# A change to a kernel

A Trainium2 kernel in raw Bass. Each change is traced through the code before it is run; then its result is given, and at the end why.

## The inputs

From the reference program:

~~~python
D_MODEL = 1024
BATCH = 1
SEQ = 1024
DEPTH = 2
N_EVEN = (DEPTH + 1) // 2
N_ODD = DEPTH // 2
DN_ALPHA = (2.0 * DEPTH) ** 0.25
DN_BETA = (8.0 * DEPTH) ** -0.25
RNN_WIDTH = D_MODEL // 2
RNN_HEADS = 8
RNN_HEAD_DIM = RNN_WIDTH // RNN_HEADS
CONV_WIDTH = 4
RG_C = 8.0
MLA_HEADS = 8
MLA_NOPE = 64
MLA_ROPE = 32
MLA_V = 64
MLA_Q_RANK = D_MODEL // 4
MLA_KV_RANK = D_MODEL // 8
MLA_WIDTH = MLA_HEADS * MLA_V
ROPE_THETA = 10000.0
Q_BLOCK = 128
AB_WIDTH = RNN_WIDTH + MLA_WIDTH
AB_IN = RNN_WIDTH + AB_WIDTH + MLA_Q_RANK + MLA_KV_RANK + MLA_ROPE
SSD_INNER = 2 * D_MODEL
SSD_HEAD_DIM = 64
SSD_HEADS = SSD_INNER // SSD_HEAD_DIM
SSD_GROUPS = 4
SSD_STATE = 128
SSD_CHUNK = 128
SSD_CONV_DIM = SSD_INNER + 2 * SSD_GROUPS * SSD_STATE
SSD_IN = SSD_INNER + SSD_CONV_DIM + SSD_HEADS
DEPTH_2 = 1
MIX_WIDTH = D_MODEL
ATTN_WIDTH = MIX_WIDTH // 2
SSM_WIDTH = MIX_WIDTH - ATTN_WIDTH
HEAD_DIM = 64
N_HEADS = ATTN_WIDTH // HEAD_DIM
BLOCK = 128
SSM_GROUP = 16
D_FF = 2816
def setup_inputs(seed=0):
    out = dict(first_inputs(seed))
    for name, value in second_inputs(seed + 1).items():
        if name != "x":
            out[name + "_2"] = value
    return out
def setup_inputs(seed=0):
    import zlib
    import numpy as np
    out = dict(_drawn_inputs(seed))
    spreads = {}
    factors = {'ab_conv_b': 2.693,
     'ab_gate_a_b': 8.0,
     'ab_gate_x_b': 8.0,
     'mla_q_norm': 8.0,
     'mla_kv_norm': 8.0,
     'ssd_conv_b': 4.148,
     'a_re_2': 200.0,
     'b_glu_2': 23.167,
     'ffn2_post_g_2': 3.542,
     'a_im_2': 33.296,
     'log_dt_2': 37.944,
     'b_re_2': 45.32,
     'b_im_2': 46.936,
     'c_re_2': 45.472,
     'c_im_2': 46.256}
    for name, (base, spread) in spreads.items():
        noise = np.random.default_rng([zlib.crc32(name.encode()), seed]).standard_normal(out[name].shape)
        drawn = base * np.exp(spread * noise) if base else spread * noise
        out[name] = __import__('jax').numpy.asarray(drawn.astype(out[name].dtype))
    for name, factor in factors.items():
        out[name] = (out[name] * factor).astype(out[name].dtype)
    return out
~~~

## The kernel

This version passes the check below. Parts that the changes do not touch are left out, as marked.

~~~python
import math
from contextlib import ExitStack
import numpy as np
import concourse.bass as bass
from concourse import mybir
F32 = mybir.dt.float32
F32R = mybir.dt.float32r
I32 = mybir.dt.int32
ALU = mybir.AluOpType
ACT = mybir.ActivationFunctionType
P = 128
SEQ = 1024
# ... lines 13 to 15 left out
HALF = 512
# ... lines 17 to 22 left out
SSD_INNER, SSD_HEADS, SSD_GROUPS, SSD_P = 2048, 32, 4, 64
# ... lines 24 to 35 left out
B_IN = 0
B_OUT = B_IN + 16
B_DT = B_OUT + KT
B_SSD = B_DT + 1
SSD_BLOCKS = 18
B_FFN1 = B_SSD + SSD_GROUPS * SSD_BLOCKS
SSD_AHEAD = 3
# ... lines 43 to 52 left out
SSD_OUT = frozenset(b for (_, kind, _), b in SSD_AT.items() if kind == "out")
# ... lines 54 to 56 left out
MIX_HEAD = 6
B_MIX = B_FFN1 + FFN_BLOCKS
B_GLU = B_MIX + 16 + MIX_HEAD
B_MIXOUT = B_GLU + 4
# ... lines 61 to 64 left out
    at = 0
# ... lines 66 to 95 left out
def _build(nc, ctx, ins, out):
# ... lines 97 to 102 left out
    def at(name, kib, shape, dt=F32):
        return nc.alloc_sbuf_tensor_at(name, shape, dt, offset=base + int(kib * 1024))
    WS = at("WS", 0, [P, 2, 1024])
    WH = at("WH", 8, [P, 2, 1024], F32R)
# ... lines 107 to 112 stand in the diff
    VT = at("VT", 26.5, [P, VEC_COLS])
    SM = at("SM", 28.25, [P, 320])
    EP = at("EP", 29.65625, [P, 24])
    EDX = at("EDX", 29.75, [P, TT, SSD_HEADS])
# ... lines 117 to 144 left out
    YFIRST = at("YFIRST", 29.75, [P, HALF])
# ... lines 146 to 204 left out
    ZH = at("ZH", 160, [P, 4, SEQ], F32R)
    ZF = at("ZF", 96, [P, 4, SEQ])
    ZL = at("ZL", 112, [P, 4, SEQ], F32R)
# ... lines 208 to 211 left out
    SQPS = [None] + [at(f"SQP{u}", 156 if u == 2 else 192, [P, 2, HALF]) for u in (1, 2, 3)]
    RPS = [None] + [at(f"RP{u}", 188 if u == 2 else 196, [P, 2, HALF]) for u in (1, 2, 3)]
    SQQ = [at("SQQ0", 204, [P, HALF]), at("SQQ1", 29.75, [P, HALF])]
# ... lines 215 to 217 left out
    P1S, U3S, S1F, S2F = (at(n, 16 + 2 * k, [P, HALF]) for k, n in enumerate(("P1S", "U3S", "S1F", "S2F")))
    U2S, S3F = (at(n, 60 + 2 * k, [P, HALF]) for k, n in enumerate(("U2S", "S3F")))
    PH = at("PH", 32, [P, 7, HALF], F32R)
    PL = at("PL", 46, [P, 7, HALF], F32R)
    TQH = at("TQH", 128, [P, 16, HALF], F32R)
    TQL = at("TQL", 160, [P, 16, HALF], F32R)
    XLF = at("XLF", 96, [P, KT, SEQ])
    TQF = at("TQF", 160, [P, 16, HALF])
    GB = at("GB", 192, [P, 4, HALF])
    PS = [ctx.enter_context(nc.psum_tensor(f"PS{k}", [P, 1024], F32)) for k in range(2)]
    PA = ctx.enter_context(nc.psum_tensor("PA", [P, 1024], F32))
    PB = ctx.enter_context(nc.psum_tensor("PB", [P, 1024], F32))
    XRES = nc.dram_tensor("x_residual", [KT, P, SEQ], F32, kind="Internal").ap()
    HID_D = nc.dram_tensor("ffn_hidden", [2 * FT, P, HALF], F32, kind="Internal").ap()
# ... lines 232 to 243 left out
    def load_block(sp, b, src, cols=1024, i=None, per=0, kt=KT, view=None):
# ... lines 245 to 247 left out
        for dst, part in (view(WS[:, s]) if view else [(WS[:, s, 0:cols].rearrange("p (k c) -> p k c", k=kt), src)]):
# ... lines 249 to 264 left out
    LO_H, HI_H = slice(0, HALF), slice(HALF, SEQ)
    KR_BLOCK = B_IN + 15
    KR_DMAS = 8
    def load_count(b, i=None, per=0):
        n = 16 * (b // 2 + 1)
# ... lines 270 to 275 stand in the diff
        s, n = b % 2, times(b, i, per)
        ks = range(kt) if ks is None else ks
        if ks[0] == 0:
            pe.wait_ge(W_LO[s], n)
            if i is not None or n > 1:
                pe.wait_ge(PS_READ[s], n - 1)
        for k in ks:
            if after:
                after(k)
            terms = [(WH, hi), (WH, lo), (WL, hi)]
            for j, (w, x) in enumerate(terms):
                for c in ([half(0), half(1)] if h is None else [half(h)]):
                    last = nc.tensor.matmul(PS[s][0:width, c], w[:, s, k * width:(k + 1) * width], x[:, k, c],
                                            start=(k == 0 and j == 0), stop=(k == kt - 1 and j == 2))
        if ks[-1] == kt - 1:
            last.then_inc(BLOCK_DONE[s], 1)
    SQ, SUMMED, RSTD = (sem(n) for n in ("squares", "squares_summed", "rstd"))
    MROW = sem("mean_row_sums")
    NORM = {}
    at_sq = at_root = 0
    for name, kts in (("q", 2), ("kv", 1), ("ln1", 16), ("g0", 4), ("g1", 4), ("g2", 4), ("g3", 4), ("ln2", 16)):
        NORM[name] = (at_root, at_sq, kts)
        at_sq += kts
        at_root += 2 if kts == 16 else 1
    def norm_squares(act, name, x, wait=None, i=None, bufs=T):
        turn, sq0, kts = NORM[name]
# ... lines 302 to 308 left out
    def norm_rstd(act, steps, name, n, eps, i=None, bufs=T):
        turn, sq0, kts = NORM[name]
        act.wait_ge(SUMMED, sq0 + kts + (0 if i is None else i * kts))
        steps.link(nc.scalar.activation(bufs[0][:], PA[:], ACT.Ln, bias=EP[:, eps:eps + 1], scale=1.0 / n))
        nc.scalar.activation(bufs[1][:], bufs[0][:], ACT.Exp, scale=-0.5).then_inc(RSTD, 1)
    def norm_rows(pe, name, i=None, bufs=T):
        turn, sq0, kts = NORM[name]
        d_sq = 0 if i is None else i * kts
        for k in range(kts):
            pe.wait_ge(SQ, sq0 + k + 1 + d_sq)
            for h in range(2):
                last = nc.tensor.matmul(PA[:, h * HALF:(h + 1) * HALF], ONES[:], bufs[k % 2][:, h * HALF:(h + 1) * HALF],
# ... lines 321 to 326 left out
    def const_pool(pool, st):
# ... lines 328 to 330 left out
        st(ms(ONES[:], 1.0))
# ... lines 332 to 339 left out
        st(sel(out=GT[:], in_=ONES[:], compare_op=ALU.is_gt, fill=0.0, base=0, pattern=[[-1, P]], channel_multiplier=1))
        st(sel(out=LE[:], in_=ONES[:], compare_op=ALU.is_ge, fill=0.0, base=0, pattern=[[1, P]], channel_multiplier=-1))
# ... lines 342 to 351 left out
    def vec_loads():
# ... lines 353 to 366 left out
        for name, src in (("dtb", "ssd_dt_bias"), ("alog", "ssd_a_log"), ("ssd_d", "ssd_d")):
            yield vec(name, 0, SSD_HEADS), ins[src].broadcast_to([P, SSD_HEADS])
    def vecs_sync(eng, n0, n1):
        if n0 == 0:
            eng.dma_start(POSI[NOPE:NOPE + ROPE, :], ins["positions"].broadcast_to([ROPE, SEQ])).then_inc(VECS1, 16)
# ... lines 372 to 382 left out
    PAB = (PA, PB)
# ... lines 384 to 386 left out
    X_PS = (PA, PB, PS[0], PS[1], PA, PB, PA, PB)
# ... lines 388 to 398 left out
    def x_products(pe, j, h):
        if h == 0:
            pe.wait_ge(W_LO[j], 1)
        for k in range(KT):
            for i, (w, x) in enumerate(((WH, XH), (WH, XL), (WL, XH))):
                last = nc.tensor.matmul(PS[j][:, half(h)], w[:, j, k * P:(k + 1) * P], x[:, k, half(h)],
# ... lines 405 to 495 left out
        load_block(sp, KR_BLOCK, None, view=kr_view)
    def rope_tensor(pe):
# ... lines 498 to 501 left out
        nc.tensor.matmul(PB[:, 1:2], SM[0:1, P:2 * P], ONES[0:1, 0:1], start=True, stop=True).then_inc(ROPE_F, 1)
# ... lines 503 to 542 left out
    def in1_tensor(pe):
        for j in range(16):
# ... lines 545 to 550 left out
            if j == 9:
                pe.wait_ge(RG_SCALAR, rg_gated(1))
                norm_rows(pe, "q", bufs=LB)
            if j == 11:
                pe.wait_ge(RSTD, 1)
                norm_rows(pe, "kv", bufs=LB)
    def in1_scalar(act, st):
        for j in range(16):
            b = B_IN + j
            if 7 <= j < 15:
# ... lines 561 to 563 left out
                nc.scalar.activation(G[:, j - 7], PS[b % 2][:], ACT.Silu).then_inc(PS_READ[b % 2], 1)
            if j == 15:
# ... lines 566 to 568 left out
                nc.scalar.activation(T[2][RR], PS[b % 2][RS_], ACT.Copy).then_inc(SMALL_A, 1)
# ... lines 570 to 588 left out
    def in1_vector(dve, st):
        dve.wait_ge(VECS1, N_VECS1)
        for j in range(16):
# ... lines 592 to 596 left out
            elif j < 7:
                nc.vector.tensor_copy(Y[:, j], PS[b % 2][:]).then_inc(PS_READ[b % 2], 1)
# ... lines 599 to 620 left out
    RGP, RG_SCALAR, RG_VECTOR = (sem(n) for n in ("rg_products", "rg_by_scalar", "rg_by_vector"))
    def rg_gated(t):
        return 10 * (t // 2) + 2 * (t % 2) + 2
# ... lines 624 to 638 left out
    def rg_tensor(pe, t):
# ... lines 640 to 644 left out
        elif t == 2:
            pe.wait_ge(RSTD, 2)
        else:
            pe.wait_ge(RG_SCALAR, rg_gated(t - 1))
# ... lines 649 to 653 left out
    def rg_gates(act, t):
        if t == 2:
            act.wait_ge(RG_VECTOR, 4)
        for k, (dst, b) in enumerate(((RGR, "ga_b"), (RGI, "gx_b"))):
            act.wait_ge(RGP, 2 * t + k + 1)
            nc.scalar.activation(dst[:, t % 2], PAB[k][:], ACT.Sigmoid, bias=vec(b, t)).then_inc(RG_SCALAR, 1)
    def rg_decay(act, t):
# ... lines 661 to 663 left out
        act.wait_ge(RG_SCALAR, rg_gated(t))
        nc.scalar.activation(RGAA[:, t % 2], RGR[:, t % 2], ACT.Exp, scale=c).then_inc(RG_SCALAR, 1)
        act.wait_ge(RG_SCALAR, rg_decayed(t) - 1)
        nc.scalar.activation(RGR[:, t % 2], RGR[:, t % 2], ACT.Tanh, scale=c).then_inc(RG_SCALAR, 1)
    def rg_roots(act, t0):
        for t in (t0, t0 + 1):
            act.wait_ge(RG_VECTOR, 4 * (t // 2) + t % 2 + 1)
            nc.scalar.activation(RGR[:, t % 2], RGR[:, t % 2], ACT.Sqrt, scale=-1.0).then_inc(RG_SCALAR, 1)
    def rg_inputs(dve, st, t):
        v, j = nc.vector, t % 2
        dve.wait_ge(RG_SCALAR, rg_decayed(t))
# ... lines 675 to 677 left out
    def rg_scan(dve, st, t0):
        v = nc.vector
        for t in (t0, t0 + 1):
            dve.wait_ge(RG_SCALAR, rg_rooted(t))
            st.link(v.tensor_tensor(RGI[:, t % 2], RGI[:, t % 2], RGR[:, t % 2], ALU.mult))
            v.tensor_tensor_scan(Y[:, t], RGAA[:, t % 2], RGI[:, t % 2], 0.0, ALU.mult, ALU.add).then_inc(RG_VECTOR, 1)
    class Attention:
# ... lines 685 to 832 left out
        def read_out(self, dve, v):
# ... lines 834 to 836 left out
            src = PB[:, HALF:]
# ... lines 838 to 845 left out
        def norm_vector(self, dve, p, part):
# ... lines 847 to 854 left out
            src, d, r = self.first(p) if h == 0 else self.dst(p, 1), self.dst(p, h), PB[:, 0:HALF]
# ... lines 856 to 877 left out
    def q_norm_vector(dve, st):
# ... lines 879 to 881 left out
        dve.wait_ge(RSTD, 1)
        for k in range(2):
            nc.vector.scalar_tensor_tensor(Y[:, 4 + k], Y[:, 4 + k], vec("qn", k), LB[1][:], ALU.mult, ALU.mult).then_inc(QN, 1)
    def kv_norm_vector(dve, st):
        dve.wait_ge(RSTD, 2)
        nc.vector.scalar_tensor_tensor(Y[:, 6], Y[:, 6], vec("kvn"), LB[1][:], ALU.mult, ALU.mult).then_inc(QN, 1)
    def mla_loads(sp, st):
# ... lines 889 to 891 left out
        sp.wait_ge(PS_READ[KR_BLOCK % 2], times(KR_BLOCK))
# ... lines 893 to 911 left out
    def chunk_bank(i, c):
        return PB[:, LO_H] if i else (PS[0][:, LO_H], PS[0][:, HI_H], PS[1][:, LO_H], PS[1][:, HI_H], PB[:, LO_H], PB[:, HI_H])[c]
# ... lines 914 to 916 left out
    def project(pe, i, c):
        bank, order = chunk_bank(i, c), chunk_order(i)
# ... lines 919 to 930 left out
        if c < 4:
            pe.wait_ge(WQL[c // 2], 64 * i + 64)
            for kt in range(2):
                last = nc.tensor.matmul(bank, WUQ[:, c // 2, kt], Y[:, 4 + kt, h], start=(kt == 0), stop=(kt == 1))
        else:
            for s in range(2):
                pe.wait_ge(WQL[s], 64 * i + 64)
            last = nc.tensor.matmul(bank, WK[:].rearrange("p s c -> p (s c)"), Y[:, 6, h], start=True, stop=True)
        last.then_inc(QKP, 1)
    def project_scalar(act, i, c):
        bank, h, t = chunk_bank(i, c), half(c % 2), (i + 1) % 2
        act.wait_ge(QKP, 6 * i + chunk_order(i).index(c) + 1)
        if c < 4:
            nc.scalar.activation(QT[t][0:NOPE, c // 2, h], bank[0:NOPE], ACT.Copy)
            nc.scalar.activation(RTMP[RR, c // 2, h], bank[RS_], ACT.Copy).then_inc(QKC, 1)
        else:
            nc.scalar.activation(KTT[t][0:NOPE, 0, h], bank[0:NOPE], ACT.Copy)
            nc.scalar.activation(KTT[t][0:NOPE, 1, h], bank[NOPE:P], ACT.Copy).then_inc(QKC, 1)
    def project_vector(dve, st, i, c):
# ... lines 950 to 952 left out
        bank, h, t, s = chunk_bank(i, c), half(c % 2), (i + 1) % 2, c // 2
        dve.wait_ge(QKC, 6 * i + chunk_order(i).index(c) + 1)
        st(tt(QT[t][RR, s, h], bank[RR], COS[RR, h], ALU.mult))
# ... lines 956 to 967 left out
    def mla_beside_scalar(act, v):
        for _, i, c in mla_chunks(v):
            project_scalar(act, i, c)
    def mla_between(dve, st, v):
        if v < 4 * TT:
            for _, i, c in mla_chunks(v):
# ... lines 974 to 977 left out
    mla.before_norm = mla_before_norm
    mla.ready, mla.beside, mla.beside_scalar, mla.between = mla_ready, mla_beside, mla_beside_scalar, mla_between
    def mla_tensor(pe):
        pe.wait_ge(QN, 3)
# ... lines 982 to 987 stand in the diff
        for t in range(TT):
            if t >= 2:
                pe.wait_ge(VCOP, t - 1)
            nc.tensor.matmul(PA[:, half(t % 2)].rearrange("p (h c) -> p h c", h=MLA_HEADS), Y[:, 6, t * P:(t + 1) * P],
# ... lines 992 to 998 left out
    def mla_scalar(act):
# ... lines 1000 to 1002 left out
        for t in range(TT):
            act.wait_ge(VPROD, t + 1)
            nc.scalar.activation(VTOK[:, t], PA[:, half(t % 2)], ACT.Copy).then_inc(VCOP, 1)
        mla.scalar(act, 0, 4 * TT)
    def mla_vector(dve, st):
        v = nc.vector
        dve.wait_ge(PS_READ[KR_BLOCK % 2], times(KR_BLOCK))
# ... lines 1010 to 1042 left out
        for k in range(KT):
            act.wait_ge(GHI, k + 1)
            nc.scalar.activation(HH[:, k], T[k % 2][:], ACT.Copy).then_inc(XHI, 1)
    w_ab_out = ins["ab_w_out"][0].rearrange("(k p) c -> p k c", p=P)
    def out1_sync(sp):
# ... lines 1048 to 1053 stand in the diff
        for m in range(KT):
            b = b0 + m
            dve.wait_ge(BLOCK_DONE[b % 2], times(b))
            nc.vector.tensor_tensor(ACC[:, m], ACC[:, m], PS[b % 2][:], ALU.add).then_inc(PS_READ[b % 2], 1)
            if m == KT - 1:
# ... lines 1059 to 1074 left out
    def ln_vector(dve, st, turn, name, g, split):
# ... lines 1076 to 1081 left out
        for h in range(2):
            c = half(h)
            dve.wait_ge(RSTD, NORM[name][0] + h + 1)
# ... lines 1085 to 1092 left out
        if split:
            for k in range(KT):
                if k == 0:
                    dve.wait_ge(X_OK, 4 * KT)
# ... lines 1097 to 1102 stand in the diff
        for h in range(2):
            for k in range(KT):
                pe.wait_ge(SQ, sq0 + KT * h + k + 1)
                nc.tensor.matmul(PA[:, half(h)], ONES[:], SQB[:, k, half(h)], start=(k == 0), stop=(k == KT - 1)).then_inc(SUMMED, 1)
# ... lines 1107 to 1109 left out
    def ln_rstd(act, st, name, h):
        c = half(h)
        act.wait_ge(SUMMED, NORM[name][1] + KT * (h + 1))
        st.link(nc.scalar.activation(T[0][:, c], PA[:, c], ACT.Ln, bias=EP[:, EPS5:EPS5 + 1], scale=1.0 / D))
        nc.scalar.activation(T[1][:, c], T[0][:, c], ACT.Exp, scale=-0.5).then_inc(RSTD, 1)
# ... lines 1115 to 1140 left out
    def dt_sync(sp):
        load_block(sp, B_DT, w_ssd[:, :, SSD_INNER + SSD_CONV:], cols=KT * SSD_HEADS)
    def row_products(pe, b, k, h, width, last):
        s = b % 2
        for j, (w, x) in enumerate(((WH, XH), (WH, XL), (WL, XH))):
            i_ = nc.tensor.matmul(PS[s][0:width, half(h)], w[:, s, k * width:(k + 1) * width], x[:, k, half(h)],
                                  start=(k == 0 and j == 0), stop=(k == KT - 1 and j == 2))
        if last:
            i_.then_inc(BLOCK_DONE[s], 1)
    def dt_tensor(pe, part):
        if part == 0:
            first = SSD_AT[0, "in", 0]
# ... lines 1153 to 1158 stand in the diff
                    if k < KT:
                        pe.wait_ge(X_OK, 2 * KT + KT * h + k + 1)
                        row_products(pe, B_DT, k, h, SSD_HEADS, h == 1 and k == KT - 1)
                    if k >= late:
                        row_products(pe, first, k - late, h, P, h == 1 and k - late == KT - 1)
        elif part == 1:
            pe.wait_ge(PS_READ[B_DT % 2], times(B_DT))
            for t in range(TT):
                last = nc.tensor.transpose(PB[:, t * SSD_HEADS:(t + 1) * SSD_HEADS], DTR[0:SSD_HEADS, t * P:(t + 1) * P],
# ... lines 1168 to 1173 stand in the diff
            nc.tensor.matmul(PA[:, HALF:HALF + N_DT], GT[:], adt, start=True, stop=True)
            nc.tensor.matmul(PB[:, 0:N_DT], ONES[:], adt, start=True, stop=True)
            for a in range(2):
                last = nc.tensor.matmul(PB[:, HALF + a * P:HALF + (a + 1) * P], adt[:, a * P:(a + 1) * P], LE[:], start=True, stop=True)
            last.then_inc(DTP, 1)
    def dt_vector(dve, st, part):
# ... lines 1180 to 1182 left out
        if part == 0:
            dve.wait_ge(BLOCK_DONE[B_DT % 2], times(B_DT))
            v.tensor_copy(DTR[0:SSD_HEADS], PS[B_DT % 2][0:SSD_HEADS]).then_inc(PS_READ[B_DT % 2], 1)
            split_lo(dve, B_DT + 2, cols=cols_of(B_DT + 2))
        elif part == 1:
            dve.wait_ge(DTT_T, 1)
            st.link(v.tensor_tensor(DTT[:], PB[:, 0:N_DT].rearrange("p (t c) -> p t c", t=TT),
                                    vec("dtb", 0, 32).unsqueeze(1).broadcast_to([P, TT, SSD_HEADS]), ALU.add))
# ... lines 1191 to 1193 left out
        elif part == 2:
# ... lines 1195 to 1200 left out
            v.scalar_tensor_tensor(ADT[:], DTT[:], -1.0, vec("alog", 0, 32).unsqueeze(1).broadcast_to([P, TT, SSD_HEADS]),
                                   ALU.mult, ALU.mult).then_inc(SMALL_V, 1)
        else:
            dve.wait_ge(SMALL_A, DTD)
            st(v.tensor_tensor(EDX[:], EDX[:], DTT[:], ALU.mult))
            st.link(v.scalar_tensor_tensor(flat(NCS), PA[:, 0:N_DT], -1.0, s, ALU.mult, ALU.add))
            v.tensor_copy(EP[:, 3:4], EP[:, 0:1]).then_inc(SMALL_V, 1)
    def dt_scalar(act, part):
        if part == 0:
            split_hi(act, B_DT + 2, cols=cols_of(B_DT + 2))
# ... lines 1211 to 1215 left out
        else:
# ... lines 1217 to 1219 left out
            nc.scalar.activation(CSROW[:].rearrange("p a l -> p (a l)"), PB[:, HALF:HALF + 2 * P], ACT.Copy).then_inc(SMALL_A, 1)
            for dst, src in ((ECS, PA[:, 0:N_DT]), (EDX, PA[:, HALF:HALF + N_DT]), (CDEC, PB[:, 0:N_DT])):
# ... lines 1222 to 1226 left out
    (SSILU, STURN, SCOPY, SCB, SDEC, SMR, SYO, SYD, SST, SXDD, SSK, SPREV, SYT_OK,
     SYTURN, SGATED, SNS, SYGH, SYGL, CS_OUT) = (sem("ssd_" + n) for n in (
# ... lines 1229 to 1239 left out
    def of_group(t, g, c):
        return t[:, c, g * HPG:(g + 1) * HPG].unsqueeze(2).broadcast_to([P, HPG, SSD_P])
    heads = lambda t: t.rearrange("p (h c) -> p h c", h=HPG)
    def ssd_load(sp, g, kind, j):
        b = SSD_AT[g, kind, j]
        if kind == "out":
            src = w_ssd_out[g * GW:(g + 1) * GW, j * P:(j + 1) * P].rearrange("(k p) c -> p k c", p=P)
            load_block(sp, b, src, cols=512, kt=4)
# ... lines 1248 to 1255 left out
    def ssd_load_sums(sp, g, c):
# ... lines 1257 to 1265 left out
        src = CS_D[r:r + HPG, :].rearrange("h l -> (h l)").unsqueeze(0).broadcast_to([P, HPG * P])
        sp.dma_start(DEC[n % 2][:].rearrange("p h l -> p (h l)"), src).then_inc(CS_IN[n % 2], 16)
    def ssd_sync(sp):
        for j in range(SSD_AHEAD):
            ssd_load(sp, 0, "in", j)
        for g in range(SSD_GROUPS):
            after = ([(g + 1, "in", j) for j in range(SSD_AHEAD)] if g + 1 < SSD_GROUPS else []) + [(g, "out", m) for m in range(KT)]
# ... lines 1273 to 1280 left out
            for c in range(2, TT):
                ssd_load_sums(sp, g, c)
                if c % 2 == 0:
                    ssd_load(sp, *after[c // 2 - 1])
            for what in after[3:]:
                ssd_load(sp, *what)
    def cols_of(b):
        return 512 if b in SSD_OUT or B_GLU <= b < B_MIXOUT else 1024
    def ssd_tensor(pe):
# ... lines 1290 to 1294 left out
        for g in range(SSD_GROUPS):
# ... lines 1296 to 1309 left out
                ssd_turn_back(pe, g, f)
            if ahead:
                ssd_in(pe, g + 1, 0, range(4, KT))
            pe.wait_ge(SGATED, 4 * g + 3)
            norm_rows(pe, f"g{g}")
# ... lines 1315 to 1320 stand in the diff
    def ssd_in(pe, g, j, ks=None):
        block_products(pe, SSD_AT[g, "in", j], XH, XL, ks=ks)
    def ssd_gate_part(pe, g, n):
        block_products(pe, SSD_AT[g, "z", n // 2], XH, XL, ks=range(4 * (n % 2), 4 * (n % 2) + 4))
# ... lines 1325 to 1334 left out
    def ssd_turn_back(pe, g, f):
        if f == 0:
            pe.wait_ge(SYT_OK, TT * g + TT)
        if f >= 2:
            pe.wait_ge(SGATED, 4 * g + f - 1)
# ... lines 1340 to 1342 left out
    def ssd_scan_tensor(pe, g):
        pe.wait_ge(SCOPY, 5 * g + 5)
        pe.wait_ge(SSILU, 6 * g + 6)
        for c in range(TT):
# ... lines 1347 to 1351 left out
            if c:
                pe.wait_ge(SPREV, 7 * g + c)
                nc.tensor.matmul(PA[:, 0:GW], CT[:, tok], PREV[:], start=True, stop=True).then_inc(SYO, 1)
            if c < TT - 1:
# ... lines 1356 to 1361 stand in the diff
            for h in range(HPG):
                last = nc.tensor.matmul(PB[:, HALF + h * SSD_P:HALF + (h + 1) * SSD_P], DEC[n % 2][:, h],
                                        XTOK[:, c, h * SSD_P:(h + 1) * SSD_P], start=True, stop=True)
            last.then_inc(SYD, 1)
    def ssd_scalar(act, st):
# ... lines 1367 to 1372 left out
        for g in range(SSD_GROUPS):
# ... lines 1374 to 1383 left out
            for c in range(TT):
                if c < TT - 1:
                    ssd_decay(act, g, c + 1)
                if c % 2 == 0:
                    b = SSD_AT[g, "z", c // 2]
                    act.wait_ge(BLOCK_DONE[b % 2], times(b))
                    nc.scalar.activation(ZT[:, c // 2], PS[b % 2][:], ACT.Silu).then_inc(PS_READ[b % 2], 1)
                    split_hi(act, b + 2, cols=cols_of(b + 2))
            norm_squares(act, f"g{g}", lambda k: ZT[:, k], wait=lambda k: act.wait_ge(SGATED, 4 * g + k + 1))
# ... lines 1393 to 1425 left out
    def ssd_vector(dve, st):
# ... lines 1427 to 1434 left out
        for g in range(SSD_GROUPS):
# ... lines 1436 to 1438 left out
            for c in range(TT):
# ... lines 1440 to 1442 left out
                v.tensor_tensor(DEC[n % 2][:], DEC[n % 2][:], PB[:, 0:P].unsqueeze(1).broadcast_to([P, HPG, P]),
                                ALU.mult).then_inc(SMR, 1)
                if c:
                    ssd_add_diagonal(dve, g, c - 1)
                    dve.wait_ge(SYO, 7 * g + c)
                    st.link(v.tensor_tensor(heads(YOS[:]), heads(PA[:, 0:GW]), of_group(ECS, g, c), ALU.mult))
                if c < TT - 1:
                    dve.wait_ge(SST, 7 * g + c + 1)
                    if c == 0:
                        v.tensor_copy(PREV[:], PA[:, HALF:HALF + GW]).then_inc(SPREV, 1)
                    else:
                        dve.wait_ge(SPSC, 6 * g + c)
                        v.tensor_tensor(PREV[:], PREV[:], PA[:, HALF:HALF + GW], ALU.add).then_inc(SPREV, 1)
# ... lines 1456 to 1462 left out
            for f in range(4):
                dve.wait_ge(SYTURN, 4 * g + f + 1)
                v.tensor_tensor(ZT[:, f], ZT[:, f], PAB[f % 2][:], ALU.mult).then_inc(SGATED, 1)
            if ahead:
                ssd_conv(dve, st, g + 1, 0)
            dve.wait_ge(RSTD, NORM[f"g{g}"][0] + 1)
# ... lines 1469 to 1480 left out
            for m in range(KT):
                b = SSD_AT[g, "out", m]
                dve.wait_ge(BLOCK_DONE[b % 2], times(b))
                v.tensor_tensor(ACC[:, m], ACC[:, m], PS[b % 2][:], ALU.add).then_inc(PS_READ[b % 2], 1)
# ... lines 1485 to 1490 left out
    def ssd_add_diagonal(dve, g, c):
        dve.wait_ge(SYD, TT * g + c + 1)
        nc.vector.tensor_tensor(SYT[:, c], SYT[:, c], PB[:, HALF:HALF + GW], ALU.add).then_inc(SYT_OK, 1)
# ... lines 1494 to 1498 left out
    def ssd_pool(pool):
# ... lines 1500 to 1502 left out
        for g in range(SSD_GROUPS):
# ... lines 1504 to 1506 left out
            skip = vec("ssd_d", g * HPG, HPG).unsqueeze(2).broadcast_to([P, HPG, SSD_P])
# ... lines 1508 to 1522 left out
    P_SQ, P_SUM, P_ROWS, P_RSTD = (sem("post_" + n) for n in ("squares", "summed", "rows", "rstd"))
# ... lines 1524 to 1557 left out
    def post_rows(pe, u, h):
        pe.wait_ge(P_SUM, 14 * (u - 1) + 7 * h + 7)
        nc.tensor.matmul(PA[:, half(h)], ONES[:], RPS[u][:, h], start=True, stop=True).then_inc(P_ROWS, 1)
    def post_log(act, st, u, h):
        act.wait_ge(P_ROWS, 2 * (u - 1) + h + 1)
        st.link(nc.scalar.activation(RPS[u][:, h], PA[:, half(h)], ACT.Ln, bias=EP[:, EPS6:EPS6 + 1], scale=1.0 / D))
    def post_exp(act, u, h):
        nc.scalar.activation(RPS[u][:, h], RPS[u][:, h], ACT.Exp, scale=-0.5).then_inc(P_RSTD, 1)
# ... lines 1566 to 1568 left out
    def post_apply(dve, u, h, rows):
        if rows and rows[0] == 0:
            dve.wait_ge(P_RSTD, 2 * (u - 1) + h + 1)
# ... lines 1572 to 1604 left out
    def pre_rows(pe, u, h):
        pe.wait_ge(Q_SUM, 14 * u + 7 * h + 7)
        nc.tensor.matmul(PB[:, half(h)], ONES[:], RPRE[:, half(h)], start=True, stop=True).then_inc(Q_ROWS, 1)
# ... lines 1608 to 1622 left out
    def tail_tensor(pe, u, hi, lo, kt, ready):
        for h in range(2):
            for m in range(KT):
                block_products(pe, tail_block(u, h, m), hi, lo, kt=kt, after=ready if h == 0 and m == 0 else None, h=h)
# ... lines 1627 to 1633 left out
    def tail_vector(dve, u, add):
        v = nc.vector
        for h in range(2):
            for m in range(KT):
                b, c = tail_block(u, h, m), half(h)
                dve.wait_ge(BLOCK_DONE[b % 2], times(b))
                if add:
                    i_ = v.tensor_tensor(ACC[:, m, c], ACC[:, m, c], PS[b % 2][:, c], ALU.add)
                else:
                    i_ = v.tensor_copy(ACC[:, m, c], PS[b % 2][:, c])
# ... lines 1644 to 1673 left out
                        pre_sum(pool, u, 0, k)
        spill_pool(pool, u, 0)
    def head_tensor(pe, u, j):
        if j == 0 and u:
# ... lines 1678 to 1683 stand in the diff
            post_apply(dve, u, 1, HEAD_POST.get(j, ()))
        for k in head_low(u, j):
            pre_low(dve, u, 1, k)
    def head_scalar(act, st, u, j):
# ... lines 1688 to 1748 left out
    QUAD_OF = {A11: "B11", S2: "T2", S1: "T1", S3: "T3", A12: "B21", A22: "T4", S4: "B22"}
    BANKS = ((PS[0][:, LO_H], PS[0][:, HI_H], PS[1][:, LO_H]), (PS[1][:, HI_H], PA[:, LO_H], PA[:, HI_H]))
    BANK_OF = {A11: 0, S2: 1, S1: 2, S3: 1, A12: 0, A22: 1, S4: 2}
# ... lines 1752 to 1756 left out
    class Rows:
        def __init__(self, part, kind):
            self.part, self.kind = part, kind
        def __getitem__(self, at_):
            _, k, c = at_
            return quad(self.kind, HID_AT[PART_PAIRS[self.part][k // 2]])[:, 2 * (k % 2) + c.start // HALF]
# ... lines 1763 to 1778 left out
    def ffn_sync(sp, turn, b0, w_in, w_out):
# ... lines 1780 to 1809 left out
        for n, nf in enumerate(FFN_PARTS):
            for m in range(KT if n < 2 else 2 * KT):
# ... lines 1812 to 1814 left out
                load_block(sp, out_block(b0, n, m), src, cols=nf * P, kt=nf)
# ... lines 1816 to 1842 left out
    def quads_tensor(pe, turn, b0):
        for b in (b0 + 4 * FFN_HEAD - 2, b0 + 4 * FFN_HEAD - 1):
            pe.wait_ge(PS_READ[b % 2], times(b))
        for n in range(QUADS):
            g, banks = QUADS * turn + n, BANKS[n % 2]
            for j in range(7):
# ... lines 1849 to 1861 left out
                hi, lo, bank = quad("hi", QUAD_OF[j]), quad("lo", QUAD_OF[j]), banks[BANK_OF[j]]
                for k in range(4):
                    for t, (w, x) in enumerate(((PH, hi), (PH, lo), (PL, hi))):
                        last = nc.tensor.matmul(bank, w[:, j, k * P:(k + 1) * P], x[:, k],
# ... lines 1866 to 1868 left out
    def ffn_tensor(pe, turn, b0):
        u = 2 * turn
        for h in range(2):
            for j in range(2 * FFN_HEAD):
                b = b0 + 2 * FFN_HEAD * h + j
                if turn == 0 and h == 0 and j == 1:
# ... lines 1875 to 1886 stand in the diff
                               after=rows_ready(pe, turn, part) if m == 0 else None)
        tail_tensor(pe, u + 1, Rows(2, "hi"), Rows(2, "lo"), FFN_PARTS[2], rows_ready(pe, turn, 2))
    def token_sums_scalar(act, turn, part):
        u = 2 * turn
# ... lines 1891 to 2022 left out
    def ffn_hidden(dve, turn, b, f, h, last):
# ... lines 2024 to 2028 left out
        v.tensor_tensor(T[0][:, d], PS[g][:, c], RPRE[:, c], ALU.mult).then_inc(PS_READ[g], 1)
# ... lines 2030 to 2034 left out
        v.tensor_tensor(T[1][:, d], PS[u][:, c], RPRE[:, c], ALU.mult).then_inc(PS_READ[u], 1)
# ... lines 2036 to 2176 left out
    def mix_tensor(pe):
# ... lines 2178 to 2184 left out
        for j in range(MIX_HEAD, 16):
            block_products(pe, mix_block(j), XH, XL)
            if j == 6:
                pe.wait_ge(S5L, 16 * 8)
                pe.wait_ge(P_RSTD, 2)
# ... lines 2190 to 2193 left out
            if 9 <= j < 13:
                f, b = j - 9, mix_block(j - 1)
                if f == 0:
                    pe.wait_ge(Q_RSTD, 4)
                    pe.wait_ge(S5_COPIES, S5CC + 2)
# ... lines 2199 to 2204 left out
    def mix_scalar(act, st):
# ... lines 2206 to 2212 left out
        for j in range(16):
# ... lines 2214 to 2220 left out
            if j == 6:
                act.wait_ge(S5_PRODUCTS, S5CT + 1)
                for r in range(2):
                    src = PA[0:64].rearrange("p (k q r c) -> p k q r c", k=2, q=S5_Q, r=2)[:, :, :, r]
                    nc.scalar.activation(CC[64 * r:64 * r + 64], src, ACT.Copy).then_inc(S5_COPIES, 1)
            if j == 15:
                act.wait_ge(SMALL_V, MULT1)
                nc.scalar.activation(LOGC[:], PA[:], ACT.Ln).then_inc(SMALL_A, 1)
# ... lines 2229 to 2232 left out
    def mix_vector(dve, st):
        tt = nc.vector.tensor_tensor
        for h in range(2):
            dve.wait_ge(Q_RSTD, 2 + h + 1)
            for j in range(MIX_HEAD):
                b, c = mix_block(j, h), half(h)
                dve.wait_ge(BLOCK_DONE[b % 2], times(b))
                tt(mix_dst(j)[:, c], PS[b % 2][:, c], RPRE[:, c], ALU.mult).then_inc(PS_READ[b % 2], 1)
# ... lines 2241 to 2328 left out
    S5_PRODUCTS, S5_COPIES, S5_RESULTS = sem("s5_products"), sem("s5_copies"), sem("s5_results")
    S5CT, S5GT, S5S, S5K, S5Yp = 0, 1, 5, 7, 11
    S5CC, S5GIN, S5KC, S5YC = 0, 2, 6, 10
    S5V, S5YZ, S5GLU, MIXL = 0, 4, 12, 16
# ... lines 2333 to 2385 left out
    def toe_loads(eng):
        eng.wait_ge(S5POOL, 3)
        for h in range(2):
            g = slice(16 * h, 16 * h + 16)
            eng.wait_ge(S5_COPIES, S5KC + 2 * h + 2)
            for j in range(S5_T):
                eng.dma_start(TOE[16 * j:16 * j + 16, g, 16 * j:], K0S[0:16, g, 0:P - 16 * j]).then_inc((UD, S5TOE)[h], 16)
    def y_stores(eng, k):
        y = Y_D.rearrange("(g c) (j n) -> j c g n", c=S5_CH, j=S5_T)
        g = slice(8 * k, 8 * k + 8)
        eng.wait_ge(S5_COPIES, S5YC + 2 * k + 2)
# ... lines 2397 to 2465 left out
    def s5_outputs(dve, st, i):
        tt = nc.vector.tensor_tensor
        L, q = st.link, slice(4 * i, 4 * i + 4)
        if i == 0:
            dve.wait_ge(S5_COPIES, S5CC + 2)
# ... lines 2471 to 2484 left out
    def s5_powers(dve, st, part):
# ... lines 2486 to 2509 left out
        elif part == 2:
            over_c = lambda t: t.unsqueeze(2).broadcast_to([P, S5_Q, S5_CH])
# ... lines 2512 to 2519 left out
    def s5_vector(dve, st):
# ... lines 2521 to 2523 left out
        L(v.tensor_copy(RMT[:], XX.unsqueeze(2).broadcast_to([P, S5_Q, S5_N])))
        L(v.memset(RMT[:, :, 0:1], 0.0))
        sr, si = SR[:].rearrange("p q n -> p (q n)"), SI[:].rearrange("p q n -> p (q n)")
        for h, (pr, pi) in enumerate(((PA, PB), (PS[0], PS[1]))):
# ... lines 2528 to 2536 left out
        for k in range(4):
# ... lines 2538 to 2545 left out
            v.tensor_copy(EP[:, 3:4], EP[:, 0:1]).then_inc(S5_RESULTS, 1)
        dve.wait_ge(S5_RESULTS, S5V + 4)
        for m in range(2):
            split_lo(dve, B_GLU + m, cols=512)
        for k in range(4):
            dve.wait_ge(S5YL[k], YL_BASE[k] + 16)
            stt(S5Y[:, k], MU[:, k], vec("dsk", k), S5Y[:, k], ALU.mult, ALU.add).then_inc(S5_RESULTS, 1)
            dve.wait_ge(S5ACT, 2 * k + 2)
            tt(ZL[:, k], ZF[:, k], ZH[:, k].bitcast(F32), ALU.subtract).then_inc(S5_RESULTS, 1)
        for m in range(4):
            b = B_GLU + m
            dve.wait_ge(PS_READ[b % 2], times(b))
            tt(ACC[:, 4 + m], ZF[:, m], T[m % 2][:], ALU.mult).then_inc(S5_RESULTS, 1)
            split_lo(dve, b + 2, cols=cols_of(b + 2))
        dve.wait_ge(S5_RESULTS, S5GLU + 4)
        for k in range(KT):
            dve.wait_ge(S5ACT, S5MIXED + k + 1)
            tt(XL[:, k], ACC[:, k], XH[:, k].bitcast(F32), ALU.subtract).then_inc(S5_RESULTS, 1)
        tail_vector(dve, 2, False)
    def s5_scalar(act, st):
        for k in range(4):
            act.wait_ge(S5_PRODUCTS, S5GT + k + 1)
            nc.scalar.activation(GIN[:, 4 * k:4 * k + 4].rearrange("p q r m -> p (q r m)"), PAB[k % 2][:], ACT.Copy).then_inc(S5_COPIES, 1)
        for k in range(4):
            act.wait_ge(S5_PRODUCTS, S5K + k + 1)
            nc.scalar.activation(s5_half(K0S, k)[0:16], s5_bank(k)[0:16], ACT.Copy).then_inc(S5_COPIES, 1)
        def copy_y(k):
            for r in range(2):
# ... lines 2574 to 2576 left out
                nc.scalar.activation(dst, src, ACT.Copy).then_inc(S5_COPIES, 1)
        def gelu(k):
            act.wait_ge(S5_RESULTS, S5YZ + 2 * k + 1)
            nc.scalar.activation(by_place(ZF[:, k]), S5Y[:, k].rearrange("p (j n) -> p n j", j=S5_T), ACT.Gelu_apprx_tanh).then_inc(S5ACT, 1)
            act.wait_ge(S5ACT, 2 * k + 1)
            nc.scalar.activation(ZH[:, k], ZF[:, k], ACT.Copy).then_inc(S5ACT, 1)
        copy_y(0)
        copy_y(1)
        act.wait_ge(S5_RESULTS, S5V + 4)
        for m in range(2):
            split_hi(act, B_GLU + m, cols=512)
# ... lines 2588 to 2594 left out
        for m in range(4):
            b = B_GLU + m
            act.wait_ge(BLOCK_DONE[b % 2], times(b))
            if m >= 2:
                act.wait_ge(S5_RESULTS, S5GLU + m - 1)
            nc.scalar.activation(T[m % 2][:], PS[b % 2][:], ACT.Sigmoid, bias=vec("bglu", m)).then_inc(PS_READ[b % 2], 1)
            split_hi(act, b + 2, cols=cols_of(b + 2))
        for k in range(KT):
            if k >= 4:
                act.wait_ge(S5_RESULTS, S5GLU + k - 3)
            nc.scalar.activation(XH[:, k], ACC[:, k], ACT.Copy).then_inc(S5ACT, 1)
        tail_scalar(act, st, 2)
    def s5_tensor(pe):
        pe.wait_ge(NORM_Y, 16)
        pe.wait_ge(S5LD, 64)
        for k in range(4):
            if k >= 2:
                pe.wait_ge(S5_COPIES, S5GIN + k - 1)
# ... lines 2613 to 2617 left out
        pe.wait_ge(S5_COPIES, S5GIN + 4)
        pairs = ((PA, PB), (PS[0], PS[1]))
# ... lines 2620 to 2636 left out
                                                start=(ri == 0), stop=(ri == 1))
                        if t == 7 and ri == 1:
                            last.then_inc(S5_PRODUCTS, 1)
        for k in range(4):
# ... lines 2641 to 2646 stand in the diff
                q, c = 4 * k + t, slice((4 * (k % 2) + t) * P, (4 * (k % 2) + t + 1) * P)
                y = [pair[r][:, c] for r in range(2)]
                for r in range(2):
                    nc.tensor.matmul(y[r], TOE[:, 2 * q + r], UG[:, 2 * q + r], start=True, stop=False)
                for ri, s in enumerate((VR, VI)):
                    for r in range(2):
                        rows = slice(64 * r, 64 * r + 64)
                        last = nc.tensor.matmul(y[r], CA[rows, ri, q, 1:].rearrange("p k c -> p (k c)"), s[rows, q],
# ... lines 2655 to 2664 stand in the diff
            sp.wait_ge(BLOCK_DONE[b % 2], times(b))
        sp.dma_start(RE[:].rearrange("p (h q) n -> p h q n", h=2), RATE_D[0].rearrange("h p q n -> p h q n")).then_inc(S5LD, 16)
        sp.dma_start(RI[:].rearrange("p (h q) n -> p h q n", h=2), RATE_D[1].rearrange("h p q n -> p h q n")).then_inc(S5LD, 16)
        sp.wait_ge(S5POOL, 1)
# ... lines 2669 to 2672 left out
        for m in range(2):
            load_block(sp, B_GLU + m, wg[:, :, m * P:(m + 1) * P], cols=512, kt=4)
# ... lines 2675 to 2682 left out
        for m in range(2, 4):
            load_block(sp, B_GLU + m, wg[:, :, m * P:(m + 1) * P], cols=512, kt=4)
# ... lines 2685 to 2689 left out
    OUT_BANKS = (PB, PS[0], PS[1], PA)
# ... lines 2691 to 2694 left out
    def out_residual(pe, i):
        if i == 0:
            pe.wait_ge(RESID, RES_COUNT[3])
        if i == 1:
            pe.wait_ge(P_RSTD, 5)
# ... lines 2700 to 2716 left out
    def out_scaled(pe, i):
# ... lines 2718 to 2723 left out
        if i == 3:
            pe.wait_ge(P_RSTD, 6)
# ... lines 2726 to 2728 left out
    def out_tensor(pe):
        out_scaled(pe, 0)
        pe.wait_ge(P_SUM, 14 * 2 + 7 + 7)
        for i in range(4):
            last = nc.tensor.matmul(PA[:, i:i + 1], RPS[3][:, 1, i * P:(i + 1) * P], ONES[:, 0:1], start=True, stop=True)
# ... lines 2734 to 2736 left out
    def out_vector(dve):
        dve.wait_ge(P_RSTD, 6)
# ... lines 2739 to 2741 left out
    def out_scalar(act, st):
        act.wait_ge(P_ROWS, 6)
        st.link(nc.scalar.activation(SM[:, 0:4], PA[:, 0:4], ACT.Ln, bias=EP[:, EPS6:EPS6 + 1], scale=1.0 / D))
        nc.scalar.activation(SM[:, 4:8], SM[:, 0:4], ACT.Exp, scale=-0.5).then_inc(P_RSTD, 1)
# ... lines 2746 to 2755 left out
    def _(sp):
# ... lines 2757 to 2767 left out
    def _(pool):
# ... lines 2769 to 2792 left out
    def _(pe):
# ... lines 2794 to 2799 left out
        ln_tensor(pe, 1, "ln2")
# ... lines 2801 to 2807 left out
    def _(act):
# ... lines 2809 to 2824 left out
    def _(dve):
# ... lines 2826 to 2854 left out
~~~

## The check

Each version is built for the chip and then run in the instruction-level simulator with its race detector on. The run must end, and the outputs must be finite and agree with the reference within bounds. A version can fail by a data race, a semaphore race, a deadlock, NaN or inf, wrong values, a read of memory that it has not written, or a refusal by the build. The simulator fills memory that was never written with NaN and refuses most reads of bytes that still belong to an earlier tile.

## Change 1, to the kernel above

~~~diff
--- before.py
+++ after.py
@@ -107,6 +107,7 @@
     WL = at("WL", 16, [P, 2, 1024], F32R)
     IDENT = at("IDENT", 24, [P, P])
     ONES = at("ONES", 24.5, [P, P])
+    STEADY = at("STEADY", 24, [P, 2 * P])
     GT = at("GT", 25, [P, P])
     LE = at("LE", 25.5, [P, P])
     CMASK = at("CMASK", 26, [P, P])
@@ -270,6 +271,9 @@
         if b >= KR_BLOCK and b % 2 == KR_BLOCK % 2:
             n += 16 * (KR_DMAS - 1)
         return n if i is None else n + i * (8 * per)
+    def keep_busy(bank, n):
+        for _ in range(n):
+            nc.tensor.matmul(bank[:, 0:2 * P], ONES[:], STEADY[:], start=True, stop=True)
     def half(h):
         return slice(0, SEQ) if h is None else slice(h * HALF, (h + 1) * HALF)
     def block_products(pe, b, hi, lo, kt=KT, i=None, per=0, after=None, width=P, h=None, ks=None):
@@ -982,6 +986,9 @@
         for c in FIRST_ORDER:
             if c in (0, 2):
                 b = KR_BLOCK - 1 if (KR_BLOCK - 1) % 2 == c // 2 else KR_BLOCK
+                if b == KR_BLOCK:
+                    pe.wait_ge(RG_SCALAR, rg_gated(3))
+                    keep_busy(PA, 9)
                 pe.wait_ge(PS_READ[c // 2], times(b))
             project(pe, 0, c)
         pe.wait_ge(WKVL, 16)
@@ -1048,6 +1055,7 @@
         for m in range(KT):
             load_block(sp, B_OUT + m, w_ab_out[:, :, m * P:(m + 1) * P])
     def out1_tensor(pe):
+        keep_busy(PA, 8)
         for m in range(KT):
             block_products(pe, B_OUT + m, HH, HL, after=(lambda k: pe.wait_ge(X_OK, TT + k + 1)) if m == 0 else None)
     def acc_vector(dve, st, b0, turn):
@@ -1097,6 +1105,7 @@
                 st(v.tensor_scalar(ACC[:, k], ACC[:, k], DN_ALPHA, None, ALU.mult))
     def ln_tensor(pe, turn, name):
         sq0 = NORM[name][1]
+        keep_busy(PA, 4)
         pe.wait_ge(LN_VECTOR, LN_TURN * turn + MSUM + 1)
         for h in range(2):
             nc.tensor.matmul(PB[:, half(h)], ONES[:], T[2][:, half(h)], start=True, stop=True).then_inc(MROW, 1)
@@ -1153,6 +1162,7 @@
             for b in (B_DT, first):
                 pe.wait_ge(W_LO[b % 2], times(b))
                 pe.wait_ge(PS_READ[b % 2], times(b) - 1)
+            keep_busy(PS[B_DT % 2], 5)
             for h in range(2):
                 late = KT // 2 * h
                 for k in range(KT + late):
@@ -1168,6 +1178,7 @@
                                            IDENT[0:SSD_HEADS, 0:SSD_HEADS])
             last.then_inc(DTT_T, 1)
         else:
+            keep_busy(PA, 8)
             pe.wait_ge(SMALL_V, DTA)
             adt = ADT[:].rearrange("p t h -> p (t h)")
             nc.tensor.matmul(PA[:, 0:N_DT], LE[:], adt, start=True, stop=True)
@@ -1315,6 +1326,9 @@
             if ahead:
                 ssd_in(pe, g + 1, 1)
                 ssd_in(pe, g + 1, 2)
+            else:
+                pe.wait_ge(SGATED, 4 * g + 4)
+                keep_busy(PB, 14)
             for m in range(KT):
                 block_products(pe, SSD_AT[g, "out", m], YGH, YGL, kt=4,
                                after=(lambda k: pe.wait_ge(SYGL, 4 * g + k + 1)) if m == 0 else None)
@@ -1356,6 +1370,8 @@
                 pe.wait_ge(SXDD, 7 * g + c + 1)
                 nc.tensor.matmul(PA[:, HALF:HALF + GW], BTOK[:, c], XDD[c % 2][:], start=True, stop=True).then_inc(SST, 1)
                 ssd_gate_part(pe, g, c + 1)
+            else:
+                keep_busy(PA[:, HALF:], 6)
             pe.wait_ge(SMR, n + 1)
             if c:
                 pe.wait_ge(SYT_OK, n)
@@ -1678,6 +1694,8 @@
             post_rows(pe, u, 1)
             pre_rows(pe, u, 0)
         if j == 6:
+            if u == 2:
+                keep_busy(PA, 9)
             pre_rows(pe, u, 1)
     def head_vector(dve, u, j):
         if u:
@@ -1875,12 +1893,18 @@
                     block_products(pe, b, XH, XL, h=h, ks=range(0, 2))
                     pre_rows(pe, 0, 0)
                     block_products(pe, b, XH, XL, h=h, ks=range(2, KT))
+                    pe.wait_ge(RSTD, NORM["ln2"][0] + 2)
+                    keep_busy(PA, 15)
                 else:
+                    if turn and h == 0 and j == MIX_HEAD:
+                        pe.wait_ge(P_RSTD, 2 * u)
+                        keep_busy(PA, 12)
                     block_products(pe, b, XH, XL, after=x_half_ready(pe, u, h) if j == 0 else None, h=h)
                 if h == 0:
                     head_tensor(pe, u, j)
         quads_tensor(pe, turn, b0)
         pe.wait_ge(SNAP, 6 * (QUADS * turn + QUADS - 1) + 4)
+        keep_busy(PS[1], 6)
         for part in range(2):
             for m in range(KT):
                 block_products(pe, out_block(b0, part, m), Rows(part, "hi"), Rows(part, "lo"), kt=FFN_PARTS[part],
@@ -2641,6 +2665,8 @@
             h, pair = k // 2, pairs[k // 2]
             if k % 2 == 0:
                 pe.wait_ge(S5_COPIES, S5KC + 2 * h + 2)
+                if k == 0:
+                    keep_busy(PA, 11)
                 pe.wait_ge((UD, S5TOE)[h], (16, 0)[h] + 16 * S5_T)
             pe.wait_ge(S5_RESULTS, S5V + k + 1)
             for t in range(4):
@@ -2655,10 +2681,17 @@
                                                 start=False, stop=(ri == 1))
                         if t == 3 and ri == 1:
                             last.then_inc(S5_PRODUCTS, 1)
+        pe.wait_ge(S5_COPIES, S5YC + 4)
+        keep_busy(PA, 8)
         pe.wait_ge(S5_COPIES, S5YC + 8)
         for m in range(4):
-            block_products(pe, B_GLU + m, ZH, ZL, kt=4, after=(lambda k: pe.wait_ge(S5_RESULTS, S5YZ + 2 * k + 2)) if m == 0 else None)
+            block_products(pe, B_GLU + m, ZH, ZL, kt=4, after=(lambda k: glu_input(pe, k)) if m == 0 else None)
+        keep_busy(PA, 8)
         tail_tensor(pe, 2, XH, XL, KT, lambda k: pe.wait_ge(S5_RESULTS, MIXL + k + 1))
+    def glu_input(pe, k):
+        if k in (2, 3):
+            keep_busy(PA, (9, 5)[k - 2])
+        pe.wait_ge(S5_RESULTS, S5YZ + 2 * k + 2)
     def s5_sync(sp):
         wg = ins["w_glu_2"][0].rearrange("(k p) c -> p k c", p=P)
         for b in (mix_block(14), mix_block(15)):
~~~

### Trace

1. The diff, hunk by hunk.
- `STEADY`: a new SBUF name at 24 KiB, [128, 256] fp32, 1024 bytes, over `IDENT` (24 to 24.5) and `ONES` (24.5 to 25).
- `keep_busy(bank, n)`: n matmuls into `bank[:, 0:256]`, `start=True, stop=True`, no semaphore.
- `mla_tensor`: wait `RG_SCALAR >= rg_gated(3)`, 9 writes of PA.
- `out1_tensor`: 8 of PA. `ln_tensor`: 4 of PA, both turns.
- `dt_tensor`: part 0, 5 of `PS[B_DT % 2]`; last part, 8 of PA.
- `ssd_tensor`, last group: wait `SGATED`, 14 of PB.
- `ssd_scan_tensor`, c = 7: 6 of PA columns 512 to 767.
- `head_tensor`, u = 2, j = 6: 9 of PA.
- `ffn_tensor`: 15 of PA, 12 of PA, 6 of `PS[1]`.
- `s5_tensor`: 11, 8, 9 + 5 (in `glu_input`) and 8 of PA.

2. Operands. Both inputs are fp32 SBUF, as in `norm_rows` (`ONES[:]` against an fp32 buffer). The output is 256 fp32 columns, 1 KiB, inside one 2 KiB bank. `PA[:, HALF:][:, 0:256]` starts bank 1 of PA. The Trainium skill, page "PSUM — Partial Sum Buffer", limits one matmul to a bank, which holds. It also warns that `first_mm` clears the written-bits of the whole bank, and that two engines in one bank collide even on disjoint columns. Each site is therefore tested per bank.

3. Who writes the bytes of `STEADY`? No instruction writes under that name. The printed writer is `st(ms(ONES[:], 1.0))`; the writer of `IDENT` is left out, and `IDENT` is read by a transpose in `dt_tensor`. Are bytes written under one name readable under another? The kernel depends on it: `ZL` is F32R, and `XLF` [F32] and `TQF` are second names at fixed offsets, `TQF` with exactly the offset and shape of `TQL` (160 KiB, [128, 16, 512]). These are fixed-offset tensors with no slot to inherit. The bytes are those of two constants, finite once `const_pool` has run. No printed name other than these covers 24 to 25 KiB: `S2F` ends at 16 + 6 + 2 = 24. Whether `TQF` is read without its own write is left out, so this stays a residual risk and not a shown fault. TensorE has read `ONES` in `rope_tensor` and `norm_rows` before the first `keep_busy`.

4. `mla_tensor`. KR_BLOCK = 15. For c = 0: (14 % 2 == 0) holds, b = 14, no insertion. For c = 2: 0 == 1 fails, b = 15, insertion. `rg_gated(3)` = 10·1 + 2·1 + 2 = 14. `rg_gates(act, 3)` reads `PAB[0]` = PA and `PAB[1]`, incrementing once each; 14 is the second. All increments come from ScalarE, one strict FIFO queue. The other PA reader, the Ln of `norm_rstd` for "kv", precedes `RSTD` 2, `kv_norm_vector` and `QN` 3, awaited at the top. The `chunk_bank` values for i = 0 are PS[0], PS[1] and PB, none PA. Can the wait block? It needs only the products of `rg_tensor(pe, 3)`; where that is called is left out.

5. `out1_tensor`. The last printed PA reader is the VTOK copy, `VCOP` up to 8. The `Attention` class may use PA and its lines are left out. Not decidable.

6. `ln_tensor`. Turn 1 follows group 3. The last PA reader is the Ln of g3, linked to `RSTD`, which VectorE awaits (`NORM["g3"][0] + 1`) before lines that are left out; TensorE awaits `SYGL` in the out blocks. The original `matmul(PA[:, half(h)], ..., start=(k == 0))` then overwrites the filler. Turn 0 follows `out1_tensor`, with no printed PA reader between.

7. `dt_tensor` part 0. B_DT = 16 + 8 + 0 = 24, slot 0. The loop just above waits `PS_READ[0] >= times(24) - 1`, so PS[0] has been read. `row_products` opens with `start=(k == 0 and j == 0)` and rewrites rows 0 to 31, and VectorE reads only `[0:SSD_HEADS]` after `BLOCK_DONE`. Clean.

8. `dt_tensor` last part. The filler moves ahead of `SMALL_V >= DTA`. The previous PA reader is `ln_rstd` of ln1, h = 0, bank 0. Part 0 waited `X_OK` for normalised rows, which `ln_vector` produces after `RSTD`. `matmul(PA[:, 0:N_DT], LE, adt, start=True)` overwrites later, and matmuls complete in program order per the Trainium skill, page "TensorE: Matmul & The Clock Gate".

9. `ssd_tensor`, g = 3. The wait is `SGATED >= 16`. The gating for f = 3 reads `PAB[1]` = PB and posts the 16th increment, so PB is free. `norm_rows` accumulates in PA only. The next PB use is the mean matmul of ln2 with `start=True`.

10. `ssd_scan_tensor`, c = 7. The reader of PA bank 1 is the `PREV` update. `SPREV` counts 7 per group (c = 0 to 6). At c = 7 TensorE waits `SPREV >= 7g + 7`, posted by the c = 6 add that reads `PA[:, HALF:HALF + GW]`. For g = 0 that is 7, for g = 3 it is 28. VectorE meanwhile reads `PA[:, 0:GW]`; GW = 2048/4 = 512, bank 0 only. The banks differ.

11. `ffn_tensor`, turn 0. NORM turns: q 0, kv 1, ln1 2, g0 to g3 4 to 7, ln2 8. The wait is `RSTD >= 10`, the last increment, after both Ln reads of PA. It sits after block b has posted `BLOCK_DONE`, and ln2's sums were issued earlier, so it can be met.

12. Turn 1, u = 2, j = 6. The wait is `P_RSTD >= 4`, which is 2(u − 1) + h + 1 for h = 1. `post_rows(pe, 2, 1)` stands in `head_tensor` under `if j == 0 and u:`, above `if j == 6`. That j is below 6, so both `post_log` reads of PA precede the wait. The filler writes bank 0, whose reader is h = 0. The `head_tensor` filler at j = 6 follows that same wait on the queue, and `pre_rows` writes PB. Both sites exist only if 2·FFN_HEAD > 6.

13. `keep_busy(PS[1], 6)`. It writes `PS[1][:, LO_H]`, which is `BANKS[0][2]`. It follows `SNAP >= 6(QUADS·turn + QUADS − 1) + 4`, the original guard for the out blocks that write both halves of PS[0] and PS[1]. The last quad reads `PS[1][:, HI_H]` or PA if odd; the readers are left out.

14. `s5_tensor`, k = 0. `S5_COPIES >= 6 + 2 = 8` covers K0S copies 0 and 1. The original then writes `pairs[0]` = (PA, PB) from column 0 with `start=True` after two more waits, on `UD` and `S5_RESULTS`. Does VectorE still read PA? `s5_vector` loops over `((PA, PB), (PS[0], PS[1]))` before posting `S5V + k + 1`, and the filler precedes that wait. The products that feed the K0S copies, and their waits, are left out, as is `s5_bank`. This is the open race candidate; the printed lines do not show it either way.

15. After the loop. `copy_y` posts two increments per k, so `S5YC + 4` = 14 covers k = 0 and 1, the readers of `pairs[0]`. The later fillers follow `S5YC + 8`. The ones in `glu_input` fall inside a group open in PS, not PA, so its written-bits survive. The block products of `tail_tensor` use PS.

16. Weighing. No increments are added or removed, every printed wait value matches a reachable count, and every filler is overwritten by a `start=True` matmul before a printed read. Possible faults, in the order met: a refusal of the `STEADY` alias read (step 3), then a PA race at the undecided sites (steps 5 and 14). None is shown by printed lines. The riskiest fully printed access is the PA bank 1 filler at c = 7, closed by `pe.wait_ge(SPREV, 7 * g + c)`. The forecast is a pass.

Verdict before the run: it passes the check (chance of passing: 66 in 100).

### Result

The version read memory that it had not written, or went out of bounds.

~~~text
RuntimeError: Attempt to read data for sbuf tensor STEADY_54 (id: 11) accessed memory that's potentially conflicting with
  - IDENT_52 (line 104, 
~~~

## Trying a fix

Steps 3 and 16 named this fault as a possible one: the read of `STEADY_54` meets `IDENT_52` (line 104); the message is cut there. `keep_busy` must read bytes under the name that wrote them. `ONES` alone suffices, with twice as many 128-column matmuls. All fillers share that line.

~~~diff
--- before.py
+++ after.py
@@ -108,5 +108,4 @@
     IDENT = at("IDENT", 24, [P, P])
     ONES = at("ONES", 24.5, [P, P])
-    STEADY = at("STEADY", 24, [P, 2 * P])
     GT = at("GT", 25, [P, P])
     LE = at("LE", 25.5, [P, P])
@@ -273,6 +272,6 @@
         return n if i is None else n + i * (8 * per)
     def keep_busy(bank, n):
-        for _ in range(n):
-            nc.tensor.matmul(bank[:, 0:2 * P], ONES[:], STEADY[:], start=True, stop=True)
+        for _ in range(2 * n):
+            nc.tensor.matmul(bank[:, 0:P], ONES[:], ONES[:], start=True, stop=True)
     def half(h):
         return slice(0, SEQ) if h is None else slice(h * HALF, (h + 1) * HALF)
~~~

Both operands are now `ONES`, written by `const_pool` under that name and already read by `rope_tensor` and `norm_rows`, so no second name touches 24 to 25 KiB. Each filler writes 128 columns of the same bank, and no semaphore count moves. The remaining risk is a PSUM race the refusal hid, at `out1_tensor`, after the quads or before the first output of `s5_tensor`, where readers are left out. A pass is the likelier end. Chance of passing: 82 in 100.

The patched version passed the check.

The run confirms that reading `ONES` under its own name is accepted and that the check finds no other failure in the patched version. It does not test fillers on the columns that the patch gives up, and the patched version was not run on a chip. The alias read is gone, so the patch cures the fault, with no order added. It gives up the 256-column filler: each call issues twice as many matmuls, on the first 128 columns of `bank` alone. The sites were run together, so none is proven singly.

## Why change 1 failed

Most reads under a fixed-offset name that no instruction has written are refused while their bytes belong to tensors written under other names, and so was this matmul's. The rule is read from the message and from the check's refusal of bytes that "still belong to an earlier tile". Before the change, `rope_tensor` read `ONES[0:1, 0:1]` and `norm_rows` read `ONES[:]`, both under the name used in `st(ms(ONES[:], 1.0))`.

By the printed code only the checker objects: the bytes are two constants, though the writer of `IDENT` is left out, and every filler is overwritten before a printed read. On a chip: not run.

The trace in hindsight. Step 3 had the deciding fact, "No instruction writes under that name", and then dismissed it: "The kernel depends on it". It assumed that `XLF` and `TQF` are read without a write of their own, while admitting for `TQF` that those lines are left out; no use of `XLF` is printed either. The printed aliases point the other way: `ZL` shares bytes with `XLF` and is written as `tt(ZL[:, k], ...)` before `block_products` reads it, `ZF` is written by `gelu`, and a second dtype is read through `ZH[:, k].bitcast(F32)`, the same name. "Fixed-offset tensors with no slot to inherit" was no protection, as the message shows.

Step 16 then ranked a read that occurs on every schedule as merely possible, and its "None is shown by printed lines" was false: the diff prints the read of `STEADY` and no write of it.

The counts of steps 4 and 10 hold. The PA race candidates of steps 5 and 14 keep their sites in the patched version, where the detector reported none; that settles nothing about the chip.

To carry over. When a change adds a fixed-offset SBUF name over existing tensors, look for an instruction that writes the bytes to be read under that name before the first read. If there is none, the simulator refuses most such reads, this matmul's included, even where the bytes hold valid constants.
